# A change to a kernel

A Trainium2 kernel in Tile for eight cores. Each change is traced through the code before it is run; then its result is given, and at the end why.

## The inputs

From the reference program:

~~~python
D_MODEL = 2048
BATCH = 1
SEQ = 512
DEPTH = 1
HEAD_DIM = 128
D_MIX = D_MODEL
N_HEADS_A = 8
N_KV_A = 2
N_HEADS_B = 8
N_KV_B = 2
D_FF = 4 * D_MODEL
D_PLE = 256
GRID_W = 64
BLOCK_Q = 128
WINDOW = 128
N_BUCKETS = 32
MAX_DISTANCE = 128
ROPE_THETA = 10000.0
EPS = 1e-6
NEG_INF = -1e30
Q_A = N_HEADS_A * HEAD_DIM
KV_A = N_KV_A * HEAD_DIM
Q_B = N_HEADS_B * HEAD_DIM
KV_B = N_KV_B * HEAD_DIM
D_IN_PROJ = Q_A + 2 * KV_A + Q_B + 2 * KV_B
kernel_name = "hybrid_axial_window_sink_encoder_layer"
_drawn_inputs = setup_float32
def setup_float32(seed: int = 0) -> dict:
    key = jax.random.key(0)
    ks = jax.random.split(key, 20)
    f32 = jnp.float32
    def nrm(k, shape, scale):
        return jax.random.normal(k, shape, f32) * scale
    def gain(k, shape):
        return 1.0 + 0.02 * jax.random.normal(k, shape, f32)
    return {
        "x": nrm(ks[0], (BATCH, SEQ, D_MODEL), 1.0),
        "p": nrm(ks[1], (DEPTH, BATCH, SEQ, D_PLE), 1.0),
        "attn_norm_g": gain(ks[2], (DEPTH, D_MODEL)),
        "w_in": nrm(ks[3], (DEPTH, D_MODEL, D_IN_PROJ), D_MODEL ** -0.5),
        "q_norm_g": gain(ks[4], (DEPTH, HEAD_DIM)),
        "k_norm_g": gain(ks[5], (DEPTH, HEAD_DIM)),
        "sink_logits": nrm(ks[6], (DEPTH, N_HEADS_B), 1.0),
        "w_out": nrm(ks[7], (DEPTH, D_MIX, D_MODEL), D_MIX ** -0.5),
        "mlp_norm_g": gain(ks[8], (DEPTH, D_MODEL)),
        "w_up": nrm(ks[9], (DEPTH, D_MODEL, D_FF), D_MODEL ** -0.5),
        "w_down": nrm(ks[10], (DEPTH, D_FF, D_MODEL), D_FF ** -0.5),
        "ple_w": nrm(ks[11], (DEPTH, D_PLE, D_MODEL), D_PLE ** -0.5),
        "ple_norm_g": gain(ks[12], (DEPTH, D_MODEL)),
        "gate_norm_g": gain(ks[13], (DEPTH, D_MODEL)),
        "w_gate": nrm(ks[14], (DEPTH, D_MODEL, D_MODEL), D_MODEL ** -0.5),
        "rel_bias_table": nrm(ks[15], (N_BUCKETS, N_HEADS_B), 0.5),
        "final_norm_g": gain(ks[16], (D_MODEL,)),
    }
def setup_float32(seed=0):
    import zlib
    import numpy as np
    out = dict(_drawn_inputs(seed))
    spreads = {}
    factors = {'attn_norm_g': 8.0,
     'q_norm_g': 8.0,
     'k_norm_g': 8.0,
     'sink_logits': 8.0,
     'mlp_norm_g': 9.494,
     'ple_norm_g': 200.0,
     'gate_norm_g': 173.267,
     'final_norm_g': 24.68}
    for name, (base, spread) in spreads.items():
        noise = np.random.default_rng([zlib.crc32(name.encode()), seed]).standard_normal(out[name].shape)
        drawn = base * np.exp(spread * noise) if base else spread * noise
        out[name] = __import__('jax').numpy.asarray(drawn.astype(out[name].dtype))
    for name, factor in factors.items():
        out[name] = (out[name] * factor).astype(out[name].dtype)
    return out
def setup_inputs():
    return {k: jnp.asarray(v).astype(jnp.bfloat16) for k, v in setup_float32(0).items()}
~~~

## The kernel

This version passes the check below.

~~~python
import math
import numpy as np
import concourse.bass as bass
from concourse import mybir
F16 = mybir.dt.float16
BF = mybir.dt.bfloat16
F32 = mybir.dt.float32
ALU = mybir.AluOpType
ACT = mybir.ActivationFunctionType
AX = mybir.AxisListType
EPS = 1e-6
NEG = -1e30
QS = 128 ** -0.5
NWB = 23
GROUPS = [list(range(8))]
def input_shard_spec():
    cores = ("core_a", "core_b", "hbm")
    return {
        "w_in": (None, None, "core_a"),
        "w_up": (None, None, cores),
        "w_down": (None, cores, None),
        "p": (None, None, cores, None),
    }
def _rope_tables():
    tok = np.arange(512)
    inv = (10000.0 ** (-np.arange(0, 64, 2, dtype=np.float32) / 64)).astype(np.float32)
    ar = (tok // 64).astype(np.float32)[:, None] * inv
    ac = (tok % 64).astype(np.float32)[:, None] * inv
    cr, sr, cc, sc = np.cos(ar), np.sin(ar), np.cos(ac), np.sin(ac)
    cos = np.concatenate([cr, cr, cc, cc], axis=1)
    ssrc = np.concatenate([sr, -sr, sc, -sc], axis=1)
    a = np.stack([cos, ssrc], axis=1)
    b = np.stack([np.ones_like(cos), np.zeros_like(cos)], axis=1)
    both = np.stack([a, b]).astype(np.float32)
    return np.ascontiguousarray(both.reshape(2, 4, 128, 2, 128).transpose(0, 2, 1, 3, 4).reshape(2, 128, 1024))
def _bucket(rel):
    n = abs(rel)
    if n < 8:
        b = n
    else:
        b = min(15, 8 + int(math.floor(math.log(n / 8) / math.log(16) * 8 + 1e-9)))
    return b + (16 if rel > 0 else 0)
def _onehot():
    o = np.zeros((33, 1024), dtype=np.float32)
    for xx in range(1024):
        rel = xx - 511
        o[32 if abs(rel) > 128 else _bucket(rel), xx] = 1.0
    return o
def _flags():
    f = np.zeros((2, 128, 16), dtype=np.float32)
    for br in range(2):
        a = 1.0 - br
        f[br, :, 0] = a
        f[br, :, 1] = 1 - a
        f[br, :, 2] = NEG * a
        f[br, :, 3:6] = -0.5 * a
        f[br, :, 6] = a * QS
        f[br, :, 7] = (1 - a) * QS
        f[br, :, 8] = -0.5
    return f
def kernel(tc, ins, outs):
    nc = tc.nc
    import ml_dtypes
    ident_d = nc.inline_tensor(np.eye(128, dtype=np.float16), name="c_ident")
    pair_np = (np.arange(128)[:, None] % 64 == np.arange(128)[None, :] % 64).astype(np.float32)
    pair_d = nc.inline_tensor(pair_np, name="c_pair")
    rope_d = nc.inline_tensor(_rope_tables(), name="c_rope")
    flag_d = nc.inline_tensor(_flags(), name="c_flag")
    oneh_d = nc.inline_tensor(_onehot().astype(ml_dtypes.bfloat16), name="c_oneh")
    with (
        tc.sbuf_pool(name="keep", bufs=1) as kp,
        tc.sbuf_pool(name="wbig", bufs=NWB) as wbig,
        tc.sbuf_pool(name="work", bufs=2) as wk,
        tc.sbuf_pool(name="small", bufs=2) as sm,
        tc.psum_pool(name="psum", bufs=8) as pp,
        tc.tile_pool(name="dram", bufs=1, space=bass.MemoryType.DRAM) as dp,
    ):
        def psum(shape, dt=F32):
            return pp.tile(shape, dt, name="bank", tag="bank")
        pid = nc.partition_id()
        br = pid // 4
        jj = pid % 4
        xs = [kp.tile([128, 2048], BF, name=f"x{t}", tag=f"x{t}") for t in range(4)]
        def wtile(shape):
            return wbig.tile(shape, BF, name="wb", tag="wb")
        def load_x(t, eng, pieces=2):
            w = 2048 // pieces
            for i in range(pieces):
                eng.dma_start(out=xs[t][:, i * w:(i + 1) * w],
                              in_=ins["x"][0, t * 128:(t + 1) * 128, i * w:(i + 1) * w])
        ident = kp.tile([128, 128], F16, name="ident")
        gat_r = kp.tile([16, 128], BF, name="gat_r")
        flag = kp.tile([128, 16], F32, name="flag")
        load_x(0, nc.sync, 4)
        nc.scalar.dma_start(out=ident[:], in_=ident_d[:, :])
        nc.scalar.dma_start(out=gat_r[:], in_=ins["attn_norm_g"][0, :].rearrange("(k p) -> k p", p=128))
        nc.scalar.dma_start(out=flag[:], in_=flag_d[bass.ds(br, 1), :, :].rearrange("a p f -> (a p) f"))
        win = [wtile([128, 4, 512]) for _ in range(4)]
        wv = ins["w_in"][0].rearrange("(k p) n -> p k n", p=128)
        for k4 in range(0, 16, 4):
            wt = win[k4 // 4]
            nc.sync.dma_start(out=wt[:, :, 0:256], in_=wv[:, k4:k4 + 4, bass.ds(jj * 256, 256)])
            nc.sync.dma_start(out=wt[:, :, 256:384],
                              in_=wv[:, k4:k4 + 4, bass.ds(1024 + (jj // 2) * 128, 128)])
            nc.sync.dma_start(out=wt[:, :, 384:512],
                              in_=wv[:, k4:k4 + 4, bass.ds(1280 + (jj // 2) * 128, 128)])
        rope = kp.tile([128, 4, 2, 128], F32, name="rope")
        nc.scalar.dma_start(out=rope[:].rearrange("p a b c -> p (a b c)"),
                            in_=rope_d[bass.ds(br, 1), :, :].rearrange("a p f -> (a p) f"))
        gqk = kp.tile([128, 2, 128], BF, name="gqk")
        nc.gpsimd.dma_start(out=gqk[:, 0, :], in_=ins["q_norm_g"][0, :].partition_broadcast(128))
        nc.gpsimd.dma_start(out=gqk[:, 1, :], in_=ins["k_norm_g"][0, :].partition_broadcast(128))
        oneh = kp.tile([33, 1024], BF, name="oneh")
        nc.gpsimd.dma_start(out=oneh[:], in_=oneh_d[:, :])
        tabm = kp.tile([33, 2], BF, name="tabm")
        nc.vector.memset(tabm[:], NEG)
        nc.gpsimd.dma_start(out=tabm[0:32, :], in_=ins["rel_bias_table"][:, bass.ds(jj * 2, 2)])
        sinkb = kp.tile([128, 2], BF, name="sinkb")
        nc.gpsimd.dma_start(out=sinkb[:], in_=ins["sink_logits"][0, bass.ds(jj * 2, 2)].partition_broadcast(128))
        for t in range(1, 4):
            load_x(t, nc.sync, 2)
        xown = kp.tile([128, 1024], BF, name="xown")
        for hf in range(2):
            nc.sync.dma_start(out=xown[hf * 64:(hf + 1) * 64, :],
                              in_=ins["x"][0, bass.ds(pid * 64, 64), hf * 1024:(hf + 1) * 1024])
        pair = kp.tile([128, 128], F32, name="pair")
        nc.sync.dma_start(out=pair[:], in_=pair_d[:, :])
        def load_big(src, cols_first):
            v = src.rearrange("(k p) n -> p k n", p=128)
            ts = [None] * 16
            for j in range(2):
                ks = list(range(16)) if cols_first else [hi * 8 + j * 4 + q for q in range(4) for hi in range(2)]
                for k in ks:
                    if ts[k] is None:
                        ts[k] = wtile([128, 2048])
                    for jo in ([j] if cols_first else range(2)):
                        for hf in range(2):
                            c = hf * 1024 + jo * 512
                            nc.sync.dma_start(out=ts[k][:, c:c + 512], in_=v[:, k, c:c + 512])
            return ts
        wout = load_big(ins["w_out"][0], True)
        gmlp = kp.tile([128, 1024], BF, name="gmlp")
        ggat = kp.tile([128, 1024], BF, name="ggat")
        gple = kp.tile([128, 1024], BF, name="gple")
        gfin = kp.tile([128, 1024], BF, name="gfin")
        def load_g(tile, src):
            for hf in range(2):
                nc.sync.dma_start(out=tile[hf * 64:(hf + 1) * 64, :],
                                  in_=src[hf * 1024:(hf + 1) * 1024].partition_broadcast(64))
        load_g(gmlp, ins["mlp_norm_g"][0, :])
        wuv = ins["w_up"][0].rearrange("(k p) n -> p k n", p=128)
        korder = [hf * 8 + j * 4 + q for j in range(2) for q in range(4) for hf in range(2)]
        wup = {}
        for i in range(0, 16, 2):
            wt = wtile([128, 2, 1024])
            for e in range(2):
                k = korder[i + e]
                wup[k] = wt[:, e, :]
                for c in range(0, 1024, 512):
                    nc.sync.dma_start(out=wt[:, e, c:c + 512], in_=wuv[:, k, c:c + 512])
        wple = [wtile([128, 2048]) for _ in range(2)]
        wpv = ins["ple_w"][0].rearrange("(k p) n -> p k n", p=128)
        for k in range(2):
            for c in range(0, 2048, 512):
                nc.sync.dma_start(out=wple[k][:, c:c + 512], in_=wpv[:, k, c:c + 512])
        wdn = [wtile([128, 2048]) for _ in range(8)]
        wdv = ins["w_down"][0].rearrange("(k p) n -> p k n", p=128)
        for n in (0, 2, 1, 3):
            for k in range(8):
                nc.sync.dma_start(out=wdn[k][:, n * 512:(n + 1) * 512], in_=wdv[:, k, n * 512:(n + 1) * 512])
        pown = kp.tile([64, 256], BF, name="pown")
        nc.sync.dma_start(out=pown[:], in_=ins["p"][0, 0, :, :])
        load_g(gple, ins["ple_norm_g"][0, :])
        load_g(ggat, ins["gate_norm_g"][0, :])
        load_g(gfin, ins["final_norm_g"][:])
        identb = kp.tile([128, 128], BF, name="identb")
        nc.vector.tensor_copy(identb[:], ident[:])
        mhalf = flag[:, 8:9]
        gps = psum([128, 16], BF)
        nc.tensor.transpose(gps[:], gat_r[:], identb[0:16, 0:16])
        gatT = kp.tile([128, 16], F32, name="gatT")
        nc.vector.tensor_copy(gatT[:], gps[:])
        geff = kp.tile([128, 2, 128], F32, name="geff")
        nc.vector.tensor_scalar(geff[:, 0, :], gqk[:, 0, :], flag[:, 6:7], flag[:, 7:8], ALU.mult, ALU.add)
        nc.vector.tensor_scalar(geff[:, 1, :], gqk[:, 1, :], flag[:, 0:1], flag[:, 1:2], ALU.mult, ALU.add)
        sink = kp.tile([128, 2], F32, name="sink")
        nc.vector.tensor_scalar(sink[:], sinkb[:], flag[:, 1:2], flag[:, 2:3], ALU.mult, ALU.add)
        ebias = []
        for h in range(2):
            lt = wk.tile([33, 128], BF, name="lt")
            nc.vector.tensor_scalar(lt[:], tabm[:, h:h + 1].to_broadcast([33, 128]), flag[0:33, 1:2], None, ALU.mult)
            fb = wk.tile([128, 1024], BF, name="fb", tag="W0", bufs=2)
            for c in range(2):
                ps = psum([128, 512])
                nc.tensor.matmul(ps[:], lhsT=lt[:], rhs=oneh[:, c * 512:(c + 1) * 512], start=True, stop=True)
                nc.scalar.copy(fb[:, c * 512:(c + 1) * 512], ps[:])
            scr = dp.tile([128, 1024], BF, name=f"scr{h}")
            nc.scalar.dma_start(out=scr[:], in_=fb[:])
            eb = kp.tile([128, 896], BF, name=f"eb{h}")
            sap = scr[:]
            skew = bass.AP(tensor=sap.tensor, offset=sap.offset + 127, ap=[[1023, 128], [1, 896]])
            nc.scalar.dma_start(out=eb[:], in_=skew)
            ebias.append(eb)
        qT = kp.tile([128, 2, 512], F16, name="qT")
        kT = kp.tile([128, 512], F16, name="kT")
        vv = kp.tile([128, 4, 128], F16, name="vv")
        for t in range(4):
            junk = wk.tile([128, 2048], BF, name="junk", tag="J", bufs=1)
            ss = sm.tile([128, 1], F32, name="ss")
            nc.scalar.activation(junk[:], xs[t][:], ACT.Square, accum_out=ss[:])
            ms = sm.tile([128, 1], F32, name="ms")
            nc.vector.tensor_scalar(ms[:], ss[:], 1.0 / 2048, EPS, ALU.mult, ALU.add)
            rs = sm.tile([128, 1], F32, name="rs")
            nc.gpsimd.tensor_tensor(rs[:], ms[:], mhalf, ALU.pow)
            u = wk.tile([128, 2048], F16, name="u", tag="W0", bufs=2)
            nc.vector.tensor_scalar(u[:], xs[t][:], rs[:], None, ALU.mult)
            uT = wk.tile([128, 16, 128], F16, name="uT", tag="W1", bufs=2)
            for hb in range(2):
                tp = psum([128, 8, 128], F16)
                for k in range(8):
                    kk = hb * 8 + k
                    nc.tensor.transpose(tp[:, k, :], u[:, kk * 128:(kk + 1) * 128], ident[:])
                if hb == 0:
                    nc.vector.tensor_tensor(uT[:, 0:8, :], tp[:],
                                            gatT[:, 0:8].unsqueeze(2).to_broadcast([128, 8, 128]), ALU.mult)
                else:
                    for k in range(8):
                        nc.scalar.activation(uT[:, 8 + k, :], tp[:, k, :], ACT.Copy, scale=gatT[:, 8 + k:9 + k])
            ps = psum([128, 512])
            for k in range(16):
                nc.tensor.matmul(ps[:], lhsT=uT[:, k, :], rhs=win[k // 4][:, k % 4, :], start=k == 0, stop=k == 15)
            ss3 = sm.tile([128, 3], F32, name="ss3")
            jk = wk.tile([128, 384], BF, name="jk", tag="J", bufs=1)
            for i in range(3):
                nc.scalar.activation(jk[:, i * 128:(i + 1) * 128], ps[:, i * 128:(i + 1) * 128], ACT.Square,
                                     accum_out=ss3[:, i:i + 1])
            ms3 = sm.tile([128, 3], F32, name="ms3")
            nc.vector.tensor_scalar(ms3[:], ss3[:], 1.0 / 128, EPS, ALU.mult, ALU.add)
            rs3 = sm.tile([128, 3], F32, name="rs3")
            nc.gpsimd.tensor_tensor(rs3[:], ms3[:], flag[:, 3:6], ALU.pow)
            nc.scalar.copy(vv[:, t, :], ps[:, 384:512])
            yg = wk.tile([128, 3, 128], F32, name="yg", bufs=1)
            for i in range(3):
                nc.vector.scalar_tensor_tensor(yg[:, i, :], ps[:, i * 128:(i + 1) * 128], rs3[:, i:i + 1],
                                               geff[:, 0 if i < 2 else 1, :], ALU.mult, ALU.mult)
            ya = wk.tile([128, 3, 128], F32, name="ya", bufs=1)
            yb = wk.tile([128, 3, 128], F32, name="yb", bufs=1)
            nc.vector.tensor_tensor(ya[:], yg[:], rope[:, t, 0, :].unsqueeze(1).to_broadcast([128, 3, 128]), ALU.mult)
            nc.vector.tensor_tensor(yb[:], yg[:], rope[:, t, 1, :].unsqueeze(1).to_broadcast([128, 3, 128]), ALU.mult)
            qk = wk.tile([128, 3, 128], F16, name="qk")
            av = ya[:].rearrange("p h (g x f) -> p (h g) x f", g=2, x=2)
            bv = yb[:].rearrange("p h (g x f) -> p (h g) x f", g=2, x=2)
            ov = qk[:].rearrange("p h (g x f) -> p (h g) x f", g=2, x=2)
            for xx in range(2):
                nc.vector.tensor_tensor(ov[:, :, xx, :], av[:, :, xx, :], bv[:, :, 1 - xx, :], ALU.add)
            tp = psum([128, 3, 128], F16)
            for i in range(3):
                nc.tensor.transpose(tp[:, i, :], qk[:, i, :], ident[:])
            nc.scalar.copy(qT[:, :, t * 128:(t + 1) * 128], tp[:, 0:2, :])
            nc.scalar.copy(kT[:, t * 128:(t + 1) * 128], tp[:, 2, :])
        osb = kp.tile([128, 8, 2, 64], F16, name="osb")
        for t in range(4):
            for h in range(2):
                ps = psum([128, 512])
                nc.tensor.matmul(ps[:], lhsT=qT[:, h, t * 128:(t + 1) * 128], rhs=kT[:], start=True, stop=True)
                st = wk.tile([128, 512], F32, name="st", tag="W0", bufs=2)
                mx = sm.tile([128, 1], F32, name="mx")
                off = 384 - 128 * t
                nc.vector.tensor_tensor_reduce(st[:], ps[:], ebias[h][:, off:off + 512], 1.0, sink[:, h:h + 1],
                                               ALU.add, ALU.max, mx[:])
                ngm = sm.tile([128, 1], F32, name="ngm")
                nc.vector.tensor_scalar(ngm[:], mx[:], -1.0, None, ALU.mult)
                pe = wk.tile([128, 512], F16, name="pe", tag="K1", bufs=4)
                sume = sm.tile([128, 1], F32, name="sume")
                nc.scalar.activation(pe[:], st[:], ACT.Exp, bias=ngm[:], accum_out=sume[:])
                es = sm.tile([128, 1], F32, name="es")
                nc.scalar.activation(es[:], sink[:, h:h + 1], ACT.Exp, bias=ngm[:])
                den = sm.tile([128, 1], F32, name="den")
                nc.vector.tensor_tensor(den[:], sume[:], es[:], ALU.add)
                rden = sm.tile([128, 1], F32, name="rden")
                nc.vector.reciprocal(rden[:], den[:])
                pn = wk.tile([128, 512], F16, name="pn", tag="K1", bufs=4)
                nc.vector.tensor_scalar(pn[:], pe[:], rden[:], None, ALU.mult)
                tp = psum([128, 4, 128], F16)
                for k in range(4):
                    nc.tensor.transpose(tp[:, k, :], pn[:, k * 128:(k + 1) * 128], ident[:])
                pT = wk.tile([128, 4, 128], F16, name="pT", tag="W1", bufs=2)
                nc.scalar.copy(pT[:], tp[:])
                po = psum([128, 128])
                for k in range(4):
                    nc.tensor.matmul(po[:], lhsT=vv[:, k, :], rhs=pT[:, k, :], start=k == 0, stop=k == 3)
                nc.vector.tensor_copy(osb[:, 2 * t:2 * t + 2, h, :], po[:].rearrange("p (s f) -> p s f", s=2))
        oall = kp.tile([128, 8, 2, 64], F16, name="oall")
        with tc.collective(replica_groups=GROUPS, shared_outs=[oall[:]], sems=1) as cc:
            (r,) = cc.sems
            n = cc.remote_dma_broadcast_einops(oall[:], osb[:], remote_sem=r, rearrange="R p S h f -> S p R h f")
            cc.wait_inc(r, n, acquire=[oall[:]])
        def pair_sum(ss):
            ps1 = psum([128, 1])
            nc.tensor.matmul(ps1[:], lhsT=pair[:], rhs=ss, start=True, stop=True)
            return ps1
        def spread(src, g, c, dst):
            mm = wk.tile([128, 512], F16, name="mm", tag="K1", bufs=4)
            nc.vector.scalar_tensor_tensor(mm[:], src, c, g, ALU.mult, ALU.mult)
            tp = psum([128, 4, 128], F16)
            for q in range(4):
                nc.tensor.transpose(tp[:, q, :], mm[:, q * 128:(q + 1) * 128], ident[:])
            nc.scalar.copy(dst, tp[:].rearrange("p q (h f) -> p q h f", h=2))
        h1 = kp.tile([128, 1024], F32, name="h1", tag="x0")
        ssh = kp.tile([128, 2], F32, name="ssh")
        mT = [kp.tile([128, 4, 2, 64], F16, name=f"mT{j}") for j in range(2)]
        mall = [kp.tile([128, 8, 4, 2, 64], F16, name=f"mall{j}", tag=f"big{j}") for j in range(2)]
        c1 = kp.tile([128, 1], F32, name="c1")
        ms0 = kp.tile([128, 1], F32, name="ms0")
        for j in range(2):
            ps = psum([128, 512])
            for k in range(16):
                for hf in range(2):
                    c = hf * 1024 + j * 512
                    nc.tensor.matmul(ps[hf * 64:(hf + 1) * 64, :], lhsT=oall[:, k // 2, k % 2, :],
                                     rhs=wout[k][:, c:c + 512], start=k == 0, stop=k == 15)
            hs = h1[:, j * 512:(j + 1) * 512]
            nc.vector.tensor_tensor(hs, ps[:], xown[:, j * 512:(j + 1) * 512], ALU.add)
            jk2 = wk.tile([128, 512], BF, name="jk2", tag="J", bufs=1)
            nc.scalar.activation(jk2[:], hs, ACT.Square, accum_out=ssh[:, j:j + 1])
            if j == 0:
                p0 = pair_sum(ssh[:, 0:1])
                nc.vector.tensor_scalar(ms0[:], p0[:], 1.0 / 1024, EPS, ALU.mult, ALU.add)
                msx = sm.tile([128, 1], F32, name="msx")
                nc.vector.tensor_scalar(msx[:], ms0[:], 64.0, None, ALU.mult)
                nc.gpsimd.tensor_tensor(c1[:], msx[:], mhalf, ALU.pow)
            spread(hs, gmlp[:, j * 512:(j + 1) * 512], c1[:], mT[j][:])
            with tc.collective(replica_groups=GROUPS, shared_outs=[mall[j][:]], sems=1) as cc:
                (r,) = cc.sems
                n = cc.remote_dma_broadcast_einops(mall[j][:], mT[j][:], remote_sem=r, repeat="R p q h f -> S p R q h f")
                cc.wait_inc(r, n, acquire=[mall[j][:]])
        sst = sm.tile([128, 1], F32, name="sst")
        nc.vector.tensor_tensor(sst[:], ssh[:, 0:1], ssh[:, 1:2], ALU.add)
        p1 = pair_sum(sst[:])
        mse = sm.tile([128, 1], F32, name="mse")
        nc.vector.tensor_scalar(mse[:], p1[:], 1.0 / 2048, EPS, ALU.mult, ALU.add)
        rms = sm.tile([128, 1], F32, name="rms")
        nc.vector.reciprocal(rms[:], mse[:])
        fac = kp.tile([128, 1], F32, name="fac")
        nc.vector.scalar_tensor_tensor(fac[:], ms0[:], 64.0, rms[:], ALU.mult, ALU.mult)
        aT = kp.tile([128, 8, 512], F16, name="aT")
        ups = [psum([128, 512]) for _ in range(8)]
        for j in range(2):
            for ff in range(8):
                for q in range(4):
                    for hf in range(2):
                        k = hf * 8 + j * 4 + q
                        nc.tensor.matmul(ups[ff][:], lhsT=wup[k][:, ff * 128:(ff + 1) * 128], rhs=mall[j][:, :, q, hf, :],
                                         start=j == 0 and q == 0 and hf == 0, stop=j == 1 and q == 3 and hf == 1)
                if j == 1:
                    rl = wk.tile([128, 512], F16, name="rl", tag="K1", bufs=4)
                    nc.scalar.activation(rl[:], ups[ff][:], ACT.Relu)
                    rv = rl[:].rearrange("p (s t i) -> p s t i", s=8, t=4)
                    nc.vector.tensor_tensor(aT[:, ff, :].rearrange("p (t s i) -> p s t i", t=4, s=8), rv, rv, ALU.mult)
        wgate = load_big(ins["w_gate"][0], False)
        pT_ = kp.tile([128, 2, 64], BF, name="pT_")
        for k in range(2):
            tp = psum([128, 64], BF)
            nc.tensor.transpose(tp[:], pown[:, k * 128:(k + 1) * 128], identb[0:64, 0:64])
            nc.scalar.copy(pT_[:, k, :], tp[:])
        ee = kp.tile([128, 1024], F32, name="ee", tag="x2")
        sse = kp.tile([128, 2], F32, name="sse")
        for j in range(2):
            ps = psum([128, 512])
            for k in range(2):
                for hf in range(2):
                    c = hf * 1024 + j * 512
                    nc.tensor.matmul(ps[hf * 64:(hf + 1) * 64, :], lhsT=pT_[:, k, :], rhs=wple[k][:, c:c + 512],
                                     start=k == 0, stop=k == 1)
            jk2 = wk.tile([128, 512], BF, name="jk2", tag="J", bufs=1)
            nc.scalar.activation(jk2[:], ps[:], ACT.Square, accum_out=sse[:, j:j + 1])
            nc.vector.tensor_tensor(ee[:, j * 512:(j + 1) * 512], ps[:], gple[:, j * 512:(j + 1) * 512], ALU.mult)
        sse2 = sm.tile([128, 1], F32, name="sse2")
        nc.vector.tensor_tensor(sse2[:], sse[:, 0:1], sse[:, 1:2], ALU.add)
        pe_ = pair_sum(sse2[:])
        msq = sm.tile([128, 1], F32, name="msq")
        nc.vector.tensor_scalar(msq[:], pe_[:], 1.0 / 2048, EPS, ALU.mult, ALU.add)
        rse = sm.tile([128, 1], F32, name="rse")
        nc.gpsimd.tensor_tensor(rse[:], msq[:], mhalf, ALU.pow)
        nc.vector.tensor_scalar(ee[:], ee[:], rse[:], 0.5, ALU.mult, ALU.mult)
        recv = [kp.tile([128, 8, 512], F16, name=f"recv{j}", tag=f"big{j}") for j in range(2)]
        h2 = kp.tile([128, 1024], F32, name="h2", tag="x1")
        ssg = kp.tile([128, 2], F32, name="ssg")
        gT = [kp.tile([128, 4, 2, 64], F16, name=f"gT{j}") for j in range(2)]
        c2 = kp.tile([128, 1], F32, name="c2")
        msg0 = kp.tile([128, 1], F32, name="msg0")
        gps2 = None
        for j in range(2):
            for hf in range(2):
                nb = hf * 2 + j
                part = wk.tile([128, 4, 512], F16, name="part", tag="W0", bufs=2)
                for t in range(4):
                    ps = psum([128, 512])
                    for k in range(8):
                        lw = aT[:, k, t * 128:(t + 1) * 128]
                        nc.tensor.matmul(ps[:], lhsT=lw, rhs=wdn[k][:, nb * 512:(nb + 1) * 512],
                                         start=k == 0, stop=k == 7)
                    if t % 2 == 0:
                        nc.vector.tensor_copy(part[:, t, :], ps[:])
                    else:
                        nc.scalar.copy(part[:, t, :], ps[:])
                dst = recv[j][hf * 64:(hf + 1) * 64, :, :]
                with tc.collective(replica_groups=GROUPS, shared_outs=[dst], sems=1) as cc:
                    (r,) = cc.sems
                    n = cc.remote_dma_broadcast_einops(dst, part[:], remote_sem=r,
                                                       rearrange="R (S i) t f -> S (t i) R f", sizes=dict(S=8))
                    cc.wait_inc(r, n, acquire=[dst])
            ps = psum([128, 512])
            for rr in range(8):
                nc.tensor.matmul(ps[:], lhsT=ident[:], rhs=recv[j][:, rr, :], start=rr == 0, stop=rr == 7)
            hs = h2[:, j * 512:(j + 1) * 512]
            nc.vector.scalar_tensor_tensor(hs, ps[:], fac[:], h1[:, j * 512:(j + 1) * 512], ALU.mult, ALU.add)
            jk2 = wk.tile([128, 512], BF, name="jk2", tag="J", bufs=1)
            nc.scalar.activation(jk2[:], hs, ACT.Square, accum_out=ssg[:, j:j + 1])
            if j == 0:
                p0 = pair_sum(ssg[:, 0:1])
                nc.vector.tensor_scalar(msg0[:], p0[:], 1.0 / 1024, EPS, ALU.mult, ALU.add)
                msx = sm.tile([128, 1], F32, name="msx")
                nc.vector.tensor_scalar(msx[:], msg0[:], 64.0, None, ALU.mult)
                nc.gpsimd.tensor_tensor(c2[:], msx[:], mhalf, ALU.pow)
                gps2 = [psum([128, 512]) for _ in range(2)]
            spread(hs, ggat[:, j * 512:(j + 1) * 512], c2[:], gT[j][:])
            for q in range(4):
                for hi in range(2):
                    k = hi * 8 + j * 4 + q
                    for jo in range(2):
                        for hf in range(2):
                            c = hf * 1024 + jo * 512
                            nc.tensor.matmul(gps2[jo][hf * 64:(hf + 1) * 64, :], lhsT=gT[j][:, q, hi, :],
                                             rhs=wgate[k][:, c:c + 512],
                                             start=j == 0 and q == 0 and hi == 0, stop=j == 1 and q == 3 and hi == 1)
        sst2 = sm.tile([128, 1], F32, name="sst2")
        nc.vector.tensor_tensor(sst2[:], ssg[:, 0:1], ssg[:, 1:2], ALU.add)
        p2 = pair_sum(sst2[:])
        msf = sm.tile([128, 1], F32, name="msf")
        nc.vector.tensor_scalar(msf[:], p2[:], 1.0 / 2048, EPS, ALU.mult, ALU.add)
        r2 = sm.tile([128, 1], F32, name="r2")
        nc.gpsimd.tensor_tensor(r2[:], msf[:], mhalf, ALU.pow)
        t2 = sm.tile([128, 1], F32, name="t2")
        nc.vector.scalar_tensor_tensor(t2[:], msg0[:], 64.0, c2[:], ALU.mult, ALU.mult)
        gsc = sm.tile([128, 1], F32, name="gsc")
        nc.vector.scalar_tensor_tensor(gsc[:], t2[:], 0.5, r2[:], ALU.mult, ALU.mult)
        h3 = kp.tile([128, 1024], F32, name="h3", tag="x3")
        ssf = kp.tile([128, 2], F32, name="ssf")
        for jo in range(2):
            sl = slice(jo * 512, (jo + 1) * 512)
            th = wk.tile([128, 512], F32, name="th", tag="W0", bufs=2)
            nc.scalar.activation(th[:], gps2[jo][:], ACT.Tanh, scale=gsc[:])
            ge = wk.tile([128, 512], F32, name="ge", tag="W1", bufs=2)
            nc.vector.scalar_tensor_tensor(ge[:], th[:], 1.0, ee[:, sl], ALU.add, ALU.mult)
            nc.vector.tensor_tensor(h3[:, sl], ge[:], h2[:, sl], ALU.add)
            jk2 = wk.tile([128, 512], BF, name="jk2", tag="J", bufs=1)
            nc.scalar.activation(jk2[:], h3[:, sl], ACT.Square, accum_out=ssf[:, jo:jo + 1])
        sst3 = sm.tile([128, 1], F32, name="sst3")
        nc.vector.tensor_tensor(sst3[:], ssf[:, 0:1], ssf[:, 1:2], ALU.add)
        p3 = pair_sum(sst3[:])
        msl = sm.tile([128, 1], F32, name="msl")
        nc.vector.tensor_scalar(msl[:], p3[:], 1.0 / 2048, EPS, ALU.mult, ALU.add)
        r3 = sm.tile([128, 1], F32, name="r3")
        nc.gpsimd.tensor_tensor(r3[:], msl[:], mhalf, ALU.pow)
        ov = outs[0][0].rearrange("(r t) (h f) -> h t r f", r=8, h=2)
        for jo in range(2):
            sl = slice(jo * 512, (jo + 1) * 512)
            fj = kp.tile([128, 512], BF, name=f"fin{jo}")
            nc.vector.scalar_tensor_tensor(fj[:], h3[:, sl], r3[:], gfin[:, sl], ALU.mult, ALU.mult)
            fall = kp.tile([128, 8, 512], BF, name=f"fall{jo}", tag=f"big{jo}")
            with tc.collective(replica_groups=GROUPS, shared_outs=[fall[:]], sems=1) as cc:
                (r,) = cc.sems
                n = cc.remote_dma_broadcast_einops(fall[:], fj[:], remote_sem=r, repeat="R p f -> S p R f")
                cc.wait_inc(r, n, acquire=[fall[:]])
            for hf in range(2):
                eng = nc.sync if hf == 0 else nc.scalar
                eng.dma_start(out=ov[hf][:, :, sl], in_=fall[hf * 64:(hf + 1) * 64, :, :])
~~~

## The check

Each version is built for the chip and then run in the instruction-level simulator with its race detector on. The run must end, and the outputs must be finite and agree with the reference within bounds. A version can fail by a data race, a semaphore race, a deadlock, NaN or inf, wrong values, a read of memory that it has not written, or a refusal by the build. The simulator fills memory that was never written with NaN and refuses most reads of bytes that still belong to an earlier tile. Tile gives a tile its slot at its first write; tiles of one tag take their slots in the order in which the code first writes them, while other ready work may be reordered; a deadlock over slots is found when the kernel is built. The race detector takes semaphore waits and drains, with what follows from them, as order. Queue order serves between TensorE's matmuls and transposes, except in the row-tile case below; on another engine it does not order a compute instruction's write after an earlier compute instruction's read, whatever the distance. It also counts as data races, when nothing orders them, two engines on one PSUM bank and 32-partition quadrant, reads included; two matmuls from different row tiles of one tiling mode into one bank and quadrant; and two Pool instructions in which different Q7 cores both read or both write the same 16 partitions, the cores being counted from each operand's start partition. A wait on an engine's compute instruction covers its earlier compute instructions. Most reads of SBUF or PSUM bytes last written under another tensor's name are refused, padding included.

## Change 1, to the kernel above

~~~diff
--- before.py
+++ after.py
@@ -77,6 +77,11 @@
     ):
         def psum(shape, dt=F32):
             return pp.tile(shape, dt, name="bank", tag="bank")
+        warm = kp.tile([128, 2], F32, name="warm")
+        nc.vector.memset(warm[:], 1.0)
+        nc.gpsimd.tensor_tensor(warm[:, 1:2], warm[:, 0:1], warm[:, 0:1], ALU.pow)
+        warm2 = kp.tile([128, 1], F32, name="warm2")
+        nc.scalar.activation(warm2[:], warm[:, 0:1], ACT.Exp)
         pid = nc.partition_id()
         br = pid // 4
         jj = pid % 4
@@ -185,6 +190,9 @@
         nc.vector.tensor_scalar(geff[:, 1, :], gqk[:, 1, :], flag[:, 0:1], flag[:, 1:2], ALU.mult, ALU.add)
         sink = kp.tile([128, 2], F32, name="sink")
         nc.vector.tensor_scalar(sink[:], sinkb[:], flag[:, 1:2], flag[:, 2:3], ALU.mult, ALU.add)
+        sts = [kp.tile([128, 514], F32, name=f"st{i}") for i in range(4)]
+        for i in range(4):
+            nc.vector.tensor_copy(sts[i][:, 512:513], sink[:, i % 2:i % 2 + 1])
         ebias = []
         for h in range(2):
             lt = wk.tile([33, 128], BF, name="lt")
@@ -204,31 +212,48 @@
         qT = kp.tile([128, 2, 512], F16, name="qT")
         kT = kp.tile([128, 512], F16, name="kT")
         vv = kp.tile([128, 4, 128], F16, name="vv")
-        for t in range(4):
+        us, uTs, pss, qks = {}, {}, {}, {}
+        DK = 11
+        def s1_norm(t):
+            npc = 4 if t == 0 else 1
             junk = wk.tile([128, 2048], BF, name="junk", tag="J", bufs=1)
-            ss = sm.tile([128, 1], F32, name="ss")
-            nc.scalar.activation(junk[:], xs[t][:], ACT.Square, accum_out=ss[:])
+            ss = sm.tile([128, 4], F32, name="ss")
+            w = 2048 // npc
+            for i in range(npc):
+                nc.scalar.activation(junk[:, i * w:(i + 1) * w], xs[t][:, i * w:(i + 1) * w], ACT.Square,
+                                     accum_out=ss[:, i:i + 1])
+            st_ = ss[:, 0:1]
+            if npc == 4:
+                sr = sm.tile([128, 1], F32, name="sr")
+                nc.vector.reduce_sum(sr[:], ss[:], axis=AX.X)
+                st_ = sr[:]
             ms = sm.tile([128, 1], F32, name="ms")
-            nc.vector.tensor_scalar(ms[:], ss[:], 1.0 / 2048, EPS, ALU.mult, ALU.add)
+            nc.vector.tensor_scalar(ms[:], st_, 1.0 / 2048, EPS, ALU.mult, ALU.add)
             rs = sm.tile([128, 1], F32, name="rs")
             nc.gpsimd.tensor_tensor(rs[:], ms[:], mhalf, ALU.pow)
-            u = wk.tile([128, 2048], F16, name="u", tag="W0", bufs=2)
-            nc.vector.tensor_scalar(u[:], xs[t][:], rs[:], None, ALU.mult)
-            uT = wk.tile([128, 16, 128], F16, name="uT", tag="W1", bufs=2)
+            us[t] = wk.tile([128, 2048], F16, name="u", tag="W0", bufs=2)
+            nc.vector.tensor_scalar(us[t][:], xs[t][:], rs[:], None, ALU.mult)
+        def s1_trans(t):
+            u = us[t]
+            uT = uTs[t] = wk.tile([128, 16, 128], F16, name="uT", tag="W1", bufs=2)
             for hb in range(2):
                 tp = psum([128, 8, 128], F16)
                 for k in range(8):
                     kk = hb * 8 + k
                     nc.tensor.transpose(tp[:, k, :], u[:, kk * 128:(kk + 1) * 128], ident[:])
-                if hb == 0:
-                    nc.vector.tensor_tensor(uT[:, 0:8, :], tp[:],
-                                            gatT[:, 0:8].unsqueeze(2).to_broadcast([128, 8, 128]), ALU.mult)
-                else:
-                    for k in range(8):
-                        nc.scalar.activation(uT[:, 8 + k, :], tp[:, k, :], ACT.Copy, scale=gatT[:, 8 + k:9 + k])
-            ps = psum([128, 512])
+                lo, hi = hb * 8, hb * 8 + 8
+                d = min(hi, DK) - lo
+                if d > 0:
+                    nc.vector.tensor_tensor(uT[:, lo:lo + d, :], tp[:, 0:d, :],
+                                            gatT[:, lo:lo + d].unsqueeze(2).to_broadcast([128, d, 128]), ALU.mult)
+                for k in range(max(d, 0), 8):
+                    nc.scalar.activation(uT[:, lo + k, :], tp[:, k, :], ACT.Copy, scale=gatT[:, lo + k:lo + k + 1])
+        def s1_proj(t):
+            ps = pss[t] = psum([128, 512])
             for k in range(16):
-                nc.tensor.matmul(ps[:], lhsT=uT[:, k, :], rhs=win[k // 4][:, k % 4, :], start=k == 0, stop=k == 15)
+                nc.tensor.matmul(ps[:], lhsT=uTs[t][:, k, :], rhs=win[k // 4][:, k % 4, :], start=k == 0, stop=k == 15)
+        def s1_rope(t):
+            ps = pss[t]
             ss3 = sm.tile([128, 3], F32, name="ss3")
             jk = wk.tile([128, 384], BF, name="jk", tag="J", bufs=1)
             for i in range(3):
@@ -247,49 +272,79 @@
             yb = wk.tile([128, 3, 128], F32, name="yb", bufs=1)
             nc.vector.tensor_tensor(ya[:], yg[:], rope[:, t, 0, :].unsqueeze(1).to_broadcast([128, 3, 128]), ALU.mult)
             nc.vector.tensor_tensor(yb[:], yg[:], rope[:, t, 1, :].unsqueeze(1).to_broadcast([128, 3, 128]), ALU.mult)
-            qk = wk.tile([128, 3, 128], F16, name="qk")
+            qk = qks[t] = wk.tile([128, 3, 128], F16, name="qk")
             av = ya[:].rearrange("p h (g x f) -> p (h g) x f", g=2, x=2)
             bv = yb[:].rearrange("p h (g x f) -> p (h g) x f", g=2, x=2)
             ov = qk[:].rearrange("p h (g x f) -> p (h g) x f", g=2, x=2)
             for xx in range(2):
                 nc.vector.tensor_tensor(ov[:, :, xx, :], av[:, :, xx, :], bv[:, :, 1 - xx, :], ALU.add)
+        def s1_qkt(t):
             tp = psum([128, 3, 128], F16)
             for i in range(3):
-                nc.tensor.transpose(tp[:, i, :], qk[:, i, :], ident[:])
+                nc.tensor.transpose(tp[:, i, :], qks[t][:, i, :], ident[:])
+            nc.scalar.copy(kT[:, t * 128:(t + 1) * 128], tp[:, 2, :])
             nc.scalar.copy(qT[:, :, t * 128:(t + 1) * 128], tp[:, 0:2, :])
-            nc.scalar.copy(kT[:, t * 128:(t + 1) * 128], tp[:, 2, :])
+        s1_norm(0)
+        s1_trans(0)
+        s1_norm(1)
+        s1_proj(0)
+        s1_trans(1)
+        s1_rope(0)
+        s1_norm(2)
+        s1_proj(1)
+        s1_qkt(0)
+        s1_trans(2)
+        s1_rope(1)
+        s1_norm(3)
+        s1_proj(2)
+        s1_qkt(1)
+        s1_trans(3)
+        s1_rope(2)
+        s1_proj(3)
+        s1_rope(3)
+        s1_qkt(2)
+        s1_qkt(3)
         osb = kp.tile([128, 8, 2, 64], F16, name="osb")
-        for t in range(4):
-            for h in range(2):
-                ps = psum([128, 512])
-                nc.tensor.matmul(ps[:], lhsT=qT[:, h, t * 128:(t + 1) * 128], rhs=kT[:], start=True, stop=True)
-                st = wk.tile([128, 512], F32, name="st", tag="W0", bufs=2)
-                mx = sm.tile([128, 1], F32, name="mx")
-                off = 384 - 128 * t
-                nc.vector.tensor_tensor_reduce(st[:], ps[:], ebias[h][:, off:off + 512], 1.0, sink[:, h:h + 1],
-                                               ALU.add, ALU.max, mx[:])
-                ngm = sm.tile([128, 1], F32, name="ngm")
-                nc.vector.tensor_scalar(ngm[:], mx[:], -1.0, None, ALU.mult)
-                pe = wk.tile([128, 512], F16, name="pe", tag="K1", bufs=4)
-                sume = sm.tile([128, 1], F32, name="sume")
-                nc.scalar.activation(pe[:], st[:], ACT.Exp, bias=ngm[:], accum_out=sume[:])
-                es = sm.tile([128, 1], F32, name="es")
-                nc.scalar.activation(es[:], sink[:, h:h + 1], ACT.Exp, bias=ngm[:])
-                den = sm.tile([128, 1], F32, name="den")
-                nc.vector.tensor_tensor(den[:], sume[:], es[:], ALU.add)
-                rden = sm.tile([128, 1], F32, name="rden")
-                nc.vector.reciprocal(rden[:], den[:])
-                pn = wk.tile([128, 512], F16, name="pn", tag="K1", bufs=4)
-                nc.vector.tensor_scalar(pn[:], pe[:], rden[:], None, ALU.mult)
-                tp = psum([128, 4, 128], F16)
-                for k in range(4):
-                    nc.tensor.transpose(tp[:, k, :], pn[:, k * 128:(k + 1) * 128], ident[:])
-                pT = wk.tile([128, 4, 128], F16, name="pT", tag="W1", bufs=2)
-                nc.scalar.copy(pT[:], tp[:])
-                po = psum([128, 128])
-                for k in range(4):
-                    nc.tensor.matmul(po[:], lhsT=vv[:, k, :], rhs=pT[:, k, :], start=k == 0, stop=k == 3)
-                nc.vector.tensor_copy(osb[:, 2 * t:2 * t + 2, h, :], po[:].rearrange("p (s f) -> p s f", s=2))
+        pes, rdens, pTs = {}, {}, {}
+        its = [(t, h) for t in range(4) for h in range(2)]
+        def at_score(i):
+            t, h = its[i]
+            ps = psum([128, 512])
+            nc.tensor.matmul(ps[:], lhsT=qT[:, h, t * 128:(t + 1) * 128], rhs=kT[:], start=True, stop=True)
+            st = sts[i % 4]
+            mx = sm.tile([128, 1], F32, name="mx")
+            off = 384 - 128 * t
+            nc.vector.tensor_tensor_reduce(st[:, 0:512], ps[:], ebias[h][:, off:off + 512], 1.0, sink[:, h:h + 1],
+                                           ALU.add, ALU.max, mx[:])
+            ngm = sm.tile([128, 1], F32, name="ngm")
+            nc.vector.tensor_scalar(ngm[:], mx[:], -1.0, None, ALU.mult)
+            pe = pes[i] = wk.tile([128, 514], F16, name="pe", bufs=2)
+            den = sm.tile([128, 1], F32, name="den")
+            nc.scalar.activation(pe[:, 0:513], st[:, 0:513], ACT.Exp, bias=ngm[:], accum_out=den[:])
+            rdens[i] = den
+        def at_norm(i):
+            rden = sm.tile([128, 1], F32, name="rden")
+            nc.vector.reciprocal(rden[:], rdens[i][:])
+            pn = wk.tile([128, 512], F16, name="pn", tag="K1", bufs=4)
+            nc.vector.tensor_scalar(pn[:], pes[i][:, 0:512], rden[:], None, ALU.mult)
+            tp = psum([128, 4, 128], F16)
+            for k in range(4):
+                nc.tensor.transpose(tp[:, k, :], pn[:, k * 128:(k + 1) * 128], ident[:])
+            pT = pTs[i] = wk.tile([128, 4, 128], F16, name="pT", tag="W1", bufs=2)
+            nc.scalar.copy(pT[:], tp[:])
+        def at_pv(i):
+            t, h = its[i]
+            po = psum([128, 128])
+            for k in range(4):
+                nc.tensor.matmul(po[:], lhsT=vv[:, k, :], rhs=pTs[i][:, k, :], start=k == 0, stop=k == 3)
+            nc.vector.tensor_copy(osb[:, 2 * t:2 * t + 2, h, :], po[:].rearrange("p (s f) -> p s f", s=2))
+        for i in range(8 + 2):
+            if i < 8:
+                at_score(i)
+            if 0 <= i - 1 < 8:
+                at_norm(i - 1)
+            if 0 <= i - 2 < 8:
+                at_pv(i - 2)
         oall = kp.tile([128, 8, 2, 64], F16, name="oall")
         with tc.collective(replica_groups=GROUPS, shared_outs=[oall[:]], sems=1) as cc:
             (r,) = cc.sems
~~~

### Trace

1. The hunks in order.
 - (a) New keep tiles `warm` [128,2] F32 and `warm2` [128,1] F32, with a memset, a Pool pow and a ScalarE Exp.
 - (b) Four keep tiles `st0`..`st3`, [128,514] F32, with column 512 filled from `sink`.
 - (c) The projection loop becomes `s1_norm`, `s1_trans`, `s1_proj`, `s1_rope` and `s1_qkt`. It touches tags J, W0, W1, bank, qk, `ss` (now 4 wide) and `sr` (new). `DK = 11` splits the evacuation.
 - (d) The attention loop becomes `at_score`, `at_norm` and `at_pv`. `st` leaves W0, `pe` leaves K1 for its own tag with 2 bufs of [128,514] F16, and `sume` and `es` disappear.

2. Warm-up. `nc.vector.memset(warm[:], 1.0)` writes both columns. Pool then reads column 0 and writes column 1, and ScalarE reads column 0 into `warm2`. Pool and ScalarE share only reads of column 0, and their writes are elsewhere. All operands are in SBUF and start at partition 0, so the Q7 cores stay on their own partitions. This closes.

3. Does `s1_norm` read columns of `ss` that nothing wrote? At t=0, npc=4 and w=512, so the pieces write columns 0..3 and `reduce_sum` reads four columns. At t=1..3, npc=1 writes column 0 and only `ss[:, 0:1]` is read. No unwritten byte is read.

4. The split of the evacuation. hb=0: lo=0, d=min(8,11)-0=8, so VectorE takes all eight blocks and the ScalarE range is empty. hb=1: lo=8, d=3, so VectorE writes uT 8..10 and ScalarE writes 11..15. Together they cover 0..15 once. Both engines read the same bank of `tp`, which the Trainium skill's PSUM page calls a collision if simultaneous, even for two reads. Tile's bank tracker serializes same-bank accesses by two engines within a tensor, so the pair is ordered. This closes.

5. Slots in the projection stage.
 - W1, two slots: uT0 and uT1. uT2 is written after `s1_proj(0)`, the last reader of uT0, is already in code order. uT3 follows `s1_proj(1)`.
 - W0, two slots: u2 follows `s1_trans(0)` and u3 follows `s1_trans(1)`. The two `fb` tiles before them are released by their scratch DMAs.
 - `qk`, two slots: qk2 follows `s1_qkt(0)`, and qk3 follows `s1_qkt(1)`.
 - Banks: between proj(1) and rope(1) come one `qkt` bank and two `trans` banks, well below 8.
 No wait in these chains points to later code, so no cycle appears.

6. The attention pipeline. Trip 0: score(0). Trip 1: score(1), norm(0). Trip 2: score(2), norm(1), pv(0). Trip 5: score(5), norm(4), pv(3). Trip 9: pv(7) only.
 - `pe` and `den` have two slots. score(2) needs slot 0, whose last readers in norm(0) came in trip 1.
 - `pT` has two slots in W1. norm(2) in trip 3 needs the slot of pT0, read by pv(0) in trip 2.
 - `rden` and `pn` are used within one norm. All dependencies go backward.

7. Is the value the same with the sink folded in? `sts[i % 4]` has column 512 from `sink[:, i % 2:i % 2 + 1]`. Step i has h = i % 2, and i % 4 has the same parity, so the column is right at i=0, 5 and 7. `tensor_tensor_reduce` writes 0:512 only, leaving 512 intact. The Exp reads 0:513, and its accumulator gives the sum over scores plus exp(sink - mx), the old `den`. Columns 513 of `st` and `pe` are never read. Values hold.

8. Space must now be added, since four `sts` tiles are permanent. Bytes per partition, padded to 32, keep pool of the old version:
 - x0..x3 16384; ident, gat_r, identb 768; flag, gatT 128; rope 4096; gqk 512; oneh 2048; tabm, sinkb, sink 96.
 - xown 2048; pair 512; four gains 8192; pown 512; geff 1024; eb 3584.
 - qT 2048; kT 1024; vv 1024; osb, oall 4096; mT 2048; big0 and big1 16384; aT 8192; pT_ 256; gT 2048; fin 2048.
 - ssh, c1, ms0, fac, sse, ssg, c2, msg0, ssf: 9 × 32 = 288.
 Running total: 16384, 17152, 17280, 21376, 21888, 23936, 24032, 26080, 26592, 34784, 35296, 36320, 39904, 41952, 42976, 44000, 48096, 50144, 66528, 74720, 74976, 77024, 79072, 79360.

9. Other pools of the old version. wbig: 23 × 4096 = 94208. work: W0 8192, W1 8192, J 4096, K1 4096, lt 512, yg/ya/yb 4608, qk 1536, in all 31232. small: 27 tags × 2 × 32 = 1728. Sum: 79360 + 94208 + 31232 + 1728 = 206528.

10. Growth. `sts`: 514 × 4 = 2056, padded to 2080, times 4 = 8320. `pe`: 1028, padded to 1056, times 2 = 2112. `warm` and `warm2`: 64. small: `sr` added, `sume` and `es` gone, net -64. W0 keeps 4096 because of `u` and `part`; K1 keeps 4 × 1024 because of `pn`, `mm` and `rl`. So nothing shrinks to pay for it. Growth is 10432, and the new total is 216960.

11. The limit. The Trainium skill's SBUF page gives 224 KiB active less 16 KiB of descriptor scratch, about 208 KiB = 212992. The old 206528 fits with 6464 free. The new 216960 exceeds it by 3968. Could unpadded sizes save it? Dropping the pad on `sts` and `pe` returns only 4 × 24 + 2 × 28 = 152 bytes, and unpadding every tiny tile returns at most about 2 KiB more. The overflow stands. Could tags share? Each tag keeps its own slots, and no new name reuses an existing tag.

12. Weighing. The dataflow, slot order, PSUM sharing and sink column all close by the lines quoted. What remains is the SBUF total, which is independent of schedule and met at build time. The only doubt is the exact usable figure. The expected result is a refusal for lack of space.

Verdict before the run: the build refuses it (chance of passing: 14 in 100).

### Result

The version was refused by the build.

~~~text
ValueError: Not enough space for pool "work" with 32.5625 kb per partition, max_allocated=0 in MemoryType.SB. There was 30.15625 kb per partition left
Pool allocated at kernel.py:91
~~~

## Trying a fix

Steps 10 and 11 found it: 31232 plus 2112 for `pe` is the 32.5625 kb of "work", against 30.15625 kb left after "keep" and "wbig". With 1664 bytes for "small", 4128 must go. The four `sts` buffers can use the slot of `aT`, first written after attention.

~~~diff
--- before.py
+++ after.py
@@ -191,5 +191,6 @@
         sink = kp.tile([128, 2], F32, name="sink")
         nc.vector.tensor_scalar(sink[:], sinkb[:], flag[:, 1:2], flag[:, 2:3], ALU.mult, ALU.add)
-        sts = [kp.tile([128, 514], F32, name=f"st{i}") for i in range(4)]
+        stb = kp.tile([128, 4, 514], F32, name="stb", tag="aT")
+        sts = [stb[:, i, :] for i in range(4)]
         for i in range(4):
             nc.vector.tensor_copy(sts[i][:, 512:513], sink[:, i % 2:i % 2 + 1])
@@ -399,5 +400,5 @@
         fac = kp.tile([128, 1], F32, name="fac")
         nc.vector.scalar_tensor_tensor(fac[:], ms0[:], 64.0, rms[:], ALU.mult, ALU.mult)
-        aT = kp.tile([128, 8, 512], F16, name="aT")
+        aT = kp.tile([128, 8, 512], F16, name="aT", tag="aT")
         ups = [psum([128, 512]) for _ in range(8)]
         for j in range(2):
~~~

The shared slot grows from 8192 to 8224 bytes and 8320 bytes of separate buffers go. That leaves 39168 bytes before "work"; 33344 and 1664 fit, with 4160 over. The first write of `aT` waits only for `at_score` work that the code places earlier, so no slot cycle arises. Each buffer keeps its sink column. The remaining risk is a race or wrong value in the reordered stages that the refusal hid. Chance of passing: 88 in 100.

The patched version passed the check.

The run confirms that all pools fit and that the reordered stages pass the check; the patched version was not run on a chip. The patch cures the fault for the check, keeps four buffers and gives up only their permanence. "waits only for `at_score` work" is false: the slot's earlier users include the fills `nc.vector.tensor_copy(sts[i][:, 512:513], sink[:, i % 2:i % 2 + 1])`. Those are earlier in the code too, so no slot cycle arises from them either. Two buffers each under `big0` and `big1` would also fit by size, untested.

## Why change 1 failed

The rule is that the padded slots of all SBUF pools, live together, must fit in the partition. The limit comes from the Trainium skill's SBUF page, about 208 KiB usable, and the build enforces it. Before the change, `st` borrowed a W0 slot that `u` and `part` needed anyway, and `pe` shared K1 with `pn`, `mm` and `rl`, so these two tiles cost nothing of their own. The change gave them 8320 and 2112 bytes of their own, and neither W0 nor K1 shrank.

On a chip. The build refuses this version, so no program exists and nothing reaches a chip.

The trace in hindsight. The forecast was right. Steps 8 to 11 decided it by adding the pools in bytes. Their margin is 160 bytes off: the keep pool with `sts` and `warm` is 87744 by the count and wbig 94208, and with the 30880 bytes left they make 212832, not the 212992 of step 11. No printed line says where the 160 bytes go.

The result settled the doubt in step 12 about whether the usable figure would refuse the version. The ordering, slot and value findings of steps 2 to 7 could not be tested by the refused build; the patched version, which keeps those stages, passed with them. It differs in where the `sts` buffers lie, so it tests step 7 with them inside one tile.

To carry over. When a change moves a tile from a shared tag to its own tag or to a permanent pool, add every pool in padded bytes: the old tag shrinks only if no remaining tile needs its size and slot count.
